# Transformer forward pass with several attention mixers and routed expert layers

A Trainium2 kernel in Tile, and a series of changes to it. Each change is traced through the code, then its result is given.

The kernel streams 2048-column weight tiles from HBM through a ring of `b8` slots, loaded on the SP queue by `Stream`, and keeps the 256 tokens of `x` in SBUF as two blocks of 128. In `moe` eight trips each serve two experts: `pair_prep` gathers the first 64 tokens of four experts with one-hot matmuls, `times` and `down` multiply by the streamed weights, and `PT` scatters the weighted result back into `x`. Blocks of 32 tokens beyond an expert's first 64 are processed by `extra`, under nested runtime conditions. TensorE accumulates in the PSUM pools `mm` and `aux`, four banks each, and ScalarE and VectorE evacuate them. The framework orders the accesses of different engines to a tile and gives each tile its pool slot at its first write.

## The inputs

The reference program's inputs, by name, type and shape:

~~~text
x: float32 [1, 256, 1024]
mem: float32 [1, 256, 1024]
g_mix: float32 [1, 1024]
w_in: float32 [1, 1024, 3840]
g_q: float32 [1, 64]
g_k: float32 [1, 64]
w_att_out: float32 [1, 512, 1024]
sgu_ln_g: float32 [1, 512]
sgu_ln_b: float32 [1, 512]
w_s: float32 [1, 4, 128, 128]
b_s: float32 [1, 4, 128]
w_sgu_out: float32 [1, 512, 1024]
w_out: float32 [1, 1024, 1024]
g_cross: float32 [1, 1024]
g_mem: float32 [1, 1024]
w_cq: float32 [1, 1024, 512]
w_ckv: float32 [1, 1024, 1024]
w_co: float32 [1, 512, 1024]
g_moe: float32 [1, 1024]
w_rg: float32 [1, 1024, 4]
b_rg: float32 [1, 4]
w_re: float32 [1, 1024, 16]
b_re: float32 [1, 16]
w_gate: float32 [1, 16, 1024, 512]
w_up: float32 [1, 16, 1024, 512]
w_down: float32 [1, 16, 512, 1024]
g_final: float32 [1024]
c_2: float32 [1, 1024]
positions_2: int32 [1, 256]
ada_w_2: float32 [2, 2, 1024, 3072]
ada_b_2: float32 [2, 2, 3072]
ln_g_2: float32 [2, 2, 1024]
ln_b_2: float32 [2, 2, 1024]
sb_w_in_2: float32 [1, 1024, 3072]
sb_w_out_2: float32 [1, 1024, 1024]
ret_w_in_2: float32 [1, 1024, 6144]
ret_gn_g_2: float32 [1, 2048]
ret_w_out_2: float32 [1, 2048, 1024]
router_w_2: float32 [1024, 16]
router_b_2: float32 [16]
moe_w_gate_2: float32 [2, 16, 1024, 512]
moe_w_up_2: float32 [2, 16, 1024, 512]
moe_w_down_2: float32 [2, 16, 512, 1024]
~~~

## The kernel

This version passes the check below. Parts that the changes do not touch are left out, as marked.

~~~python
from contextlib import ExitStack
import numpy as np
import concourse.bass as bass
from concourse import mybir
F32 = mybir.dt.float32
F32R = mybir.dt.float32r
I32 = mybir.dt.int32
AF = mybir.ActivationFunctionType
ALU = mybir.AluOpType
AX = mybir.AxisListType.X
PSUM = bass.MemoryType.PSUM
P = 128
D = 1024
EPS = 1e-6
LN_EPS = 1e-5
ALPHA = float((2 * 2) ** 0.25)
BIG = 1e30
XP, NX = 2, 4
DEPTH = 2
RING = 15
C_ID, C_TRI, C_NTRI, C_IOTA = 0, 128, 256, 384
C_SELA = 448
C_INVF = 449
C_COS, C_SIN = 450, 514
C_KEY16, C_KEY4 = 578, 594
C_ONE, C_NONE = 598, 599
C_SELW = 600
C_SELJ = 663
C_UNIT = 695
C_GRP = 711
NCST = 715
V_GMIX, V_GCROSS, V_GMEM, V_GMOE = 0, 8, 16, 24
V_C, V_GN, V_BS = 32, 40, 56
V_ADAB = 60
V_WR1, V_WR2 = 124, 380
V_B1, V_B2 = 636, 637
V_GF = 638
V_LNG, V_LNB = 646, 678
NVEC = 710
R_GFINAL, R_LNG, R_LNB, R_ADAG, R_SGU, R_MISC = 0, 2, 10, 18, 26, 28
M_GQ, M_GK = 0, 64
class Stream:
    def __init__(self, k, units, look):
        self.k, self.units, self.look = k, units, look
        self.tiles, self.ready, self.done, self.end = [], {}, 0, None
        self.of = {w: [i for i, u in enumerate(units) if (u[1] == "a") == w] for w in (False, True)}
    def load(self):
        i = len(self.tiles)
        t = self.k.b8(f"w{i}")
        self.k.nc.sync.dma_start(t[:], self.units[i][0])
        self.tiles.append(t)
    def fill(self, n, end=None):
        while len(self.tiles) - self.done < n and len(self.tiles) < (end or len(self.units)):
            self.load()
    def pop(self, ada):
        i = self.of[ada].pop(0)
        while len(self.tiles) <= i:
            self.load()
        self.done += 1
        if self.look:
            self.fill(self.look, self.end)
        return i
    def raw(self, ada=False):
        i = self.pop(ada)
        t = self.tiles[i]
        self.tiles[i] = None
        return t[:].rearrange("p (a b) -> p a b", a=4)
    def _split(self, i, h):
# ... lines 69 to 73 left out
        wh, wl = hl[:, 0:1024], hl[:, 1024:2048]
        k.nc.scalar.copy(wh, w)
        k.nc.vector.tensor_sub(wl, w, wh.bitcast(F32))
        self.ready[i, h] = hl
# ... lines 78 to 86 left out
    def halves(self):
        i = self.pop(False)
        assert self.units[i][1] == "d", (i, self.units[i])
        for h in range(2):
            if (i, h) not in self.ready:
                self._split(i, h)
            if h:
                self.split_ahead(DEPTH)
            else:
                if (i, 1) not in self.ready:
                    self._split(i, 1)
                self.split_ahead(DEPTH - 1)
            yield self.ready.pop((i, h))
class Kernel:
    def __init__(self, ctx, tc, ap, dbg=None, stop=None):
        self.tc, self.nc, self.ap, self.dbg, self.stop = tc, tc.nc, ap, dbg, stop
        mk = lambda name, bufs, **kw: ctx.enter_context(tc.tile_pool(name=name, bufs=bufs, **kw))
        self.p8 = mk("p8", 19)
        self.p4 = mk("p4", 4)
        self.p2 = mk("p2", 10)
        self.ps_ = mk("ps", 3)
        self.pc = mk("pc", 1)
        self.mmp = mk("mm", 4, space=PSUM)
        self.auxp = mk("aux", 4, space=PSUM)
        self.n = 0
    def nm(self, s):
        self.n += 1
        return f"{s}_{self.n}"
    def b8(self, name, dt=F32, shape=(P, 2048)):
        return self.p8.tile(list(shape), dt, tag="b8", name=self.nm(name))
    def b4(self, name, dt=F32, shape=(P, 1024)):
        return self.p4.tile(list(shape), dt, tag="b4", name=self.nm(name))
    def b2(self, name, dt=F32, shape=(P, 512)):
        return self.p2.tile(list(shape), dt, tag="b2", name=self.nm(name))
    def sm(self, name, shape, dt=F32, tag=None, bufs=None):
        w = int(np.prod(shape[1:]))
        w = 1 << (w - 1).bit_length()
        if tag is None:
            tag, bufs = f"s{w}", bufs or (12 if w <= 32 else 3)
        return self.ps_.tile(list(shape), dt, tag=tag, name=self.nm(name), bufs=bufs or 2)
    def keep(self, name, shape, dt=F32):
        return self.pc.tile(list(shape), dt, tag=name, name=name)
    def mm(self, name="mm"):
        return self.mmp.tile([P, 512], F32, tag="mm", name=self.nm(name))
    def aux(self, name="ax"):
        return self.auxp.tile([P, 512], F32, tag="ax", name=self.nm(name))
    def dump(self, name, ap):
        if self.dbg is not None and name in self.dbg:
            self.nc.gpsimd.dma_start(self.dbg[name], ap)
    def cst(self, a, n=1):
        return self.C[:, a : a + n]
    def vec(self, a, n=1):
        return self.V[:, a : a + n]
    def tables(self, name):
        self.tc.keep_in_program_order(self.nc.scalar.preload_act_table_set(name))
    def lnexp(self):
        self.tables("natural_log_exp_and_others")
    def rsqrt(self, ms, n, name):
# ... lines 145 to 147 left out
        self.tc.keep_in_program_order(nc.scalar.activation(y[:], ms, AF.Ln))
        nc.scalar.activation(y[:], y[:], AF.Exp, scale=-0.5)
        nc.vector.tensor_mul(t[:], y[:], y[:])
        nc.vector.tensor_mul(t[:], t[:], ms)
        nc.vector.tensor_scalar(t[:], t[:], -0.5, 1.5, ALU.mult, ALU.add)
        nc.vector.tensor_mul(y[:], y[:], t[:])
        return y
    def stats(self, x, name, st=None):
        nc = self.nc
        if st is None:
            st = self.new_stats(name)
            for t in range(2):
# ... lines 160 to 165 left out
    def new_stats(self, name):
        return self.sm(name + "s", [P, 4, 6], tag="st")
    def part_stats(self, x, st, t, n):
        self.nc.vector.bn_stats(st[:, 2 * t + n, :], x[:, t * D + n * 512 : t * D + (n + 1) * 512])
    def rms(self, x, name, st=None):
        nc = self.nc
        mv = self.stats(x, name, st)
        ms = self.sm(name + "q", [P, 2])
        nc.vector.tensor_mul(ms[:], mv[:, :, 0], mv[:, :, 0])
        nc.vector.scalar_tensor_tensor(ms[:], ms[:], EPS, mv[:, :, 1], ALU.add, ALU.add)
        return self.rsqrt(ms[:], 2, name)
    def normed(self, x, name, st=None, out=None):
        nc = self.nc
        r = self.rms(x, name, st)
        xn = self.b8(name + "n") if out is None else out
        for t in range(2):
            nc.vector.tensor_scalar(xn[:, t * D : (t + 1) * D], x[:, t * D : (t + 1) * D], r[:, t : t + 1], None, ALU.mult)
        return xn
    def rowbc(self, out, r, c0, n):
        r, c0 = r + c0 // 512, c0 % 512
        self.nc.tensor.matmul(out, self.C[:32, C_ID + r : C_ID + r + 1].to_broadcast([32, P]), self.rows[:, c0 : c0 + n], start=True, stop=True)
    def trans(self, src, name, nk, scale=None, shift=None, parts=True, full=False):
        nc = self.nc
        H = L = Y = None
        if parts:
            H = self.b8(name + "H", F32R, (P, nk, 256)) if nk > 4 else self.b4(name + "H", F32R, (P, nk, 256))
            L = self.b8(name + "L", F32R, (P, nk, 256)) if nk > 4 else self.b4(name + "L", F32R, (P, nk, 256))
        if full:
            Y = self.b8(name + "Y", F32, (P, nk, 256))
# ... lines 195 to 220 left out
    def do(self, gen):
        for _ in gen:
            pass
    def T(self, *a, **kw):
        self.do(self.trans(*a, **kw))
        return self.out
    def dense(self, H, L, nu, evac, k0=0, nk4=4, ncol=512, ps=None, begin=True, end=True):
        nc = self.nc
        if ps is None:
# ... lines 230 to 268 left out
    def setup(self):
# ... lines 270 to 282 left out
        nc.gpsimd.tensor_copy(self.tri[:, P:], self.cst(C_ONE).to_broadcast([P, P]))
    def softmax(self, ps, scale, name):
        nc = self.nc
        s3 = ps[:].rearrange("p (a b) -> p a b", a=2)
# ... lines 287 to 331 left out
        def ev_kv(t, ps):
            nc.scalar.copy(qk[:, t, 512:640], ps[:, 0:128])
            nc.vector.tensor_copy(v[:, t, :], ps[:, 128:256])
        self.do(self.dense(hH, hL, 1, ev_kv, nk4=8, ncol=256))
        def ev_q(t, ps):
            nc.scalar.copy(qk[:, t, 0:512], ps[:])
# ... lines 338 to 365 left out
        def ev_u(i):
            def f(t, ps):
                nc.scalar.activation(uv[:, i, t, :], ps[:], AF.Gelu_apprx_tanh)
            return f
# ... lines 370 to 388 left out
        def ev_g(i, n):
            def f(t, ps):
                nc.scalar.activation(sig[i][:, t * D + n * 512 : t * D + (n + 1) * 512], ps[:], AF.Tanh, scale=0.5)
            return f
        def gates():
            for i in range(2):
                for n in range(2):
                    yield from self.dense(hH, hL, 2, ev_g(i, n))
        fill = gates()
        def step(n=1):
            for _ in range(n):
                next(fill, None)
        aH = self.b4("aH", F32R, (P, 4, 256))
        aL = self.b4("aL", F32R, (P, 4, 256))
        def scores(c):
            sa, sb = self.aux("sa"), self.aux("sb")
            for qt in range(2):
                for i, s in enumerate((sa, sb)):
                    r = slice(64 * i, 64 * i + 64)
                    nc.tensor.matmul(s[:, qt * 256 : (qt + 1) * 256], qT[r, c, qt * P : (qt + 1) * P], qT[r, 4, :], start=True, stop=True, tile_position=(64 * i, 0))
            return [self.softmax(s, 0.125, "a") for s in (sa, sb)]
# ... lines 410 to 431 left out
        def ev_y(i, n):
            def f(t, ps):
                o = sig[i][:, t * D + n * 512 : t * D + (n + 1) * 512]
                nc.vector.scalar_tensor_tensor(o, o, 1.0, ps[:], ALU.add, ALU.mult)
                if i == 1:
                    a = sig[0][:, t * D + n * 512 : t * D + (n + 1) * 512]
                    nc.gpsimd.tensor_add(a, a, o)
            return f
# ... lines 440 to 449 left out
        def ev_x(n, st):
            def f(t, ps):
                o = x[:, t * D + n * 512 : t * D + (n + 1) * 512]
                nc.vector.tensor_add(o, o, ps[:])
                self.part_stats(x, st, t, n)
            return f
# ... lines 456 to 463 left out
        def ev_ck(j, ps):
            nc.vector.tensor_copy(ck[:, j, :], ps)
        def ev_cv(t, ps):
            nc.scalar.copy(cv[:, t, :], ps[:])
# ... lines 468 to 471 left out
        def ev_cq(j, ps):
            nc.scalar.copy(cq[:, j, :], ps)
# ... lines 474 to 477 left out
        def xscores(h):
            s = self.aux("xs")
            for qt in range(2):
                nc.tensor.matmul(s[:, qt * 256 : (qt + 1) * 256], cq[:, h, qt * P : (qt + 1) * P], ck[:, h, :], start=True, stop=True)
            return self.softmax(s, float(128 ** -0.5), "c")
# ... lines 483 to 537 left out
    def ada_init(self):
        nc = self.nc
        s = self.sm("sc", [P, 8])
        nc.scalar.activation(s[:], self.vec(V_C, 8), AF.Silu)
        self.sc = self.keep("sc32", [P, 8, 32])
        nc.vector.tensor_copy(self.sc[:], s[:].unsqueeze(2).to_broadcast([P, 8, 32]))
        self.ada, self.ada_open = {}, []
        self.ada_gen = self.ada_all()
# ... lines 546 to 560 left out
    def ada_post(self):
        nc = self.nc
        while self.ada_open:
            a, n, ps = self.ada_open.pop(0)
            tT = self.ada[a]
            part = self.b2("part")
            nc.scalar.copy(part[:], ps[:])
            del ps
            if n < 4:
                pt = self.aux("adt")
                for j in range(4):
                    nc.tensor.matmul(pt[:, j : j + 1], part[:, j * P : (j + 1) * P], self.cst(C_SELA), start=True, stop=True)
                b = self.vec(V_ADAB + a * 16 + n * 4, 4)
                o = tT[:, n * 4 : n * 4 + 4]
                if n < 2:
                    nc.vector.tensor_add(o, pt[:, :4], b)
                else:
                    nc.vector.scalar_tensor_tensor(o, pt[:, :4], 1.0, b, ALU.add, ALU.add)
                if n == 3:
                    if a:
                        q = self.sm("cmb", [P, 8])
                        nc.vector.tensor_mul(q[:], self.vec(V_LNB + 8 * (a - 1), 8), tT[:, 8:16])
                        nc.vector.tensor_add(tT[:, 0:8], tT[:, 0:8], q[:])
                    nc.vector.tensor_mul(tT[:, 8:16], tT[:, 8:16], self.vec(V_LNG + 8 * (a - 1) if a else V_GF, 8))
            else:
                pg = self.aux("adg")
                nc.tensor.matmul(pg[:32, :], self.sel(R_ADAG + 2 * a + n - 4), part[:], start=True, stop=True)
                nc.vector.tensor_add(self.rows[:], self.rows[:], pg[:32, :])
    def sel(self, r):
        return self.C[:, C_SELW + 31 - r : C_SELW + 63 - r]
# ... lines 591 to 600 left out
    def gate_row(self, a):
        return self.row_tile(R_ADAG + 2 * a, 1.0)
    def ada_step(self, n):
        for _ in range(n):
            next(self.ada_gen, None)
    def split_nat(self, x, name):
        nc = self.nc
        h, l = self.b8(name + "h", F32R), self.b8(name + "l", F32R)
        for t in range(2):
            s = slice(t * D, (t + 1) * D)
            nc.scalar.copy(h[:, s], x[:, s])
            nc.vector.tensor_sub(l[:, s], x[:, s], h[:, s].bitcast(F32))
        return h, l
# ... lines 614 to 685 left out
    def moe(self, xs, sc_v, sh_v, first, x, units, split_done=None, hook=None, st=None, tail=0, nada=(0, 0)):
        nc, tc, S = self.nc, self.tc, self.S
        gate = None
        S.look = 0
        S.fill(RING - 3 if first else RING - 2)
        col = lambda a: (lambda k: a[:, k : k + 1])
        self.ada_step(nada[0])
        _, _, Y = self.T(lambda t, k: xs[:, t * D + k * P : t * D + (k + 1) * P], "r", 8, scale=col(sc_v), shift=None if sh_v is None else col(sh_v), parts=False, full=True)
        self.ada_post()
        xh, xl = self.split_nat(xs, "xs")
        del xs
        v0, b0 = (V_WR1, V_B1) if first else (V_WR2, V_B2)
        ps, pl = self.aux("lp"), self.aux("lg")
        for r in range(2):
            for j in range(4):
                k = 4 * r + j
                nc.tensor.matmul(ps[32 * j : 32 * j + 32, :256], self.vec(v0 + 32 * k, 32), Y[:, k, :], start=(r == 0), stop=(r == 1), tile_position=(0, 32 * j))
        del Y
        part = self.b2("lpart", F32, (P, 256))
        nc.vector.tensor_scalar(part[:], ps[:, :256], self.vec(b0), None, ALU.add)
        for t in range(2):
            nc.tensor.matmul(pl[:, t * 32 : (t + 1) * 32], part[:, t * P : (t + 1) * P], self.cst(C_SELJ, 32), start=True, stop=True)
        S.fill(RING)
        self.ada_step(nada[1])
# ... lines 710 to 712 left out
        sel = next(r)
        pp = self.aux("pos")
        tri, ones = self.tri[:, :P], self.tri[:, P:]
        for o, ms in ((0, ((tri, 0),)), (16, ((tri, 1), (ones, 0))), (32, ((ones, 0), (ones, 1)))):
            for i, (m, t) in enumerate(ms):
                nc.tensor.matmul(pp[:, o : o + 16], m, sel[:, t, :], start=(i == 0), stop=(i == len(ms) - 1))
        pm = self.sm("pm", [P, 2, 16], tag="pm")
        nc.vector.scalar_tensor_tensor(pm[:], pp[:, 0:32].rearrange("p (t e) -> p t e", t=2), 1.0, sel[:].bitcast(F32), ALU.add, ALU.mult)
        nc.vector.tensor_scalar(pm[:], pm[:], -1.0, None, ALU.add)
        def dispatch(O, xts, px):
            n = len(xts)
            m, w = 4 // n, P * n
            for k0 in range(0, 8, m):
                ps = px(k0 // m)
                for c in range(m):
                    k = k0 + c
                    q = ps[:, c * w : (c + 1) * w]
                    for t in range(2):
                        ww = slice(t * D + k * P, t * D + (k + 1) * P)
                        nc.tensor.matmul(q, xh[:, ww], O[:, t, :], start=(t == 0), stop=False)
                        nc.tensor.matmul(q, xl[:, ww], O[:, t, :], start=False, stop=(t == 1))
                for i, xt in enumerate(xts):
                    xo = xt[:, k0 : k0 + m, :]
                    ip = ps[:].rearrange("p (c s) -> p c s", c=m)[:, :, i * P : (i + 1) * P]
                    nc.vector.tensor_mul(xo, ip, sc_v[:, k0 : k0 + m].unsqueeze(2).to_broadcast([P, m, P]))
                    if sh_v is not None:
                        nc.gpsimd.tensor_add(xo, xo, sh_v[:, k0 : k0 + m].unsqueeze(2).to_broadcast([P, m, P]))
        def prod(out, lhs, ws, c, start, stop):
            if len(ws) == 1:
                nc.tensor.matmul(out, lhs, ws[0][:, c, :], start=start, stop=stop)
                return
            for e in range(2):
                nc.tensor.matmul(out[64 * e : 64 * e + 64, :], lhs[:, 64 * e : 64 * e + 64], ws[e][:, c, :], start=start, stop=stop, tile_position=(0, 64 * e))
        def times(xt, get, ps):
            for kh in range(2):
                ws = get()
                for c in range(4):
                    k = kh * 4 + c
                    prod(ps[:], xt[:, k, :], ws, c, k == 0, k == 7)
                del ws
        def hidden(hid, pu, hT, ps):
            nc.vector.tensor_mul(hid[:], hid[:], pu[:])
            for c in range(4):
                nc.tensor.transpose(ps[:, c * P : (c + 1) * P], hid[:, c * P : (c + 1) * P], self.ident)
            nc.scalar.copy(hT[:], ps[:])
        def back(O, o0, PT, ps):
            for t in range(2):
                nc.tensor.transpose(ps[:, t * P : (t + 1) * P], O[:, t, o0 : o0 + P].bitcast(F32), self.ident)
            nc.scalar.copy(PT[:], ps[:, :256])
        def down(hT, get, w, PT, B, last=False):
            for n in range(2):
                ws = get()
                py = B["py"][n]
                for c in range(4):
                    prod(py[:], hT[:, c * P : (c + 1) * P], ws, c, c == 0, c == 3)
                del ws
            for n in range(2):
                py, yh, yl = B["py"][n], B["yh"][n], B["yl"][n]
                if gate is None:
                    nc.scalar.activation(yh[:], py[:], AF.Copy, scale=w)
                    nc.vector.scalar_tensor_tensor(yl[:], py[:], w, yh[:].bitcast(F32), ALU.mult, ALU.subtract)
                else:
                    y = B["y"]
                    nc.vector.scalar_tensor_tensor(y[:], py[:], w, gate[:, n * 512 : (n + 1) * 512], ALU.mult, ALU.mult)
                    nc.scalar.copy(yh[:], y[:])
                    nc.vector.tensor_sub(yl[:], y[:], yh[:].bitcast(F32))
                for t in range(2):
                    pc = self.aux("pc")
                    nc.tensor.matmul(pc[:], PT[:, t * P : (t + 1) * P], yh[:], start=True, stop=False)
                    nc.tensor.matmul(pc[:], PT[:, t * P : (t + 1) * P], yl[:], start=False, stop=True)
                    a = x[:, t * D + n * 512 : t * D + (n + 1) * 512]
                    nc.vector.tensor_add(a, a, pc[:])
                    if last:
                        self.part_stats(x, st, t, n)
        def tiles():
            return {
                "py": [self.mm("py") for _ in range(2)], "y": None if gate is None else self.b2("y"),
                "yh": [self.b2("yh", F32R) for _ in range(2)], "yl": [self.b2("yl", F32R) for _ in range(2)],
            }
        def pair_prep(p, cb):
            O = self.b2("O", F32R, (P, 2, 256))
            nc.vector.tensor_tensor(
                O[:].rearrange("p t (e s) -> p t e s", e=4), pm[:, :, 2 * p : 2 * p + 4].unsqueeze(3).to_broadcast([P, 2, 4, 64]),
                self.cst(C_IOTA, 64).unsqueeze(1).unsqueeze(1).to_broadcast([P, 2, 4, 64]), ALU.is_equal)
            xts = [self.b4("XT", F32, (P, 8, P)) for _ in range(2)]
            dispatch(O, xts, lambda k: self.aux("px"))
            return O, xts
        def slot_weights(p, O, cb):
            wsl, pw = self.sm("ws", [P, 2], tag="ws"), self.aux("pw")
            for i in range(2):
                for t in range(2):
                    nc.tensor.matmul(pw[:, i * 16 : (i + 1) * 16], O[:, t, i * P : (i + 1) * P].bitcast(F32), cb[:, t, :], start=(t == 0), stop=(t == 1))
            for i in range(2):
                c = i * 16 + 2 * (p + i)
                nc.vector.tensor_copy(wsl[:64, i : i + 1], pw[:64, c : c + 1])
                nc.vector.tensor_copy(wsl[64:, i : i + 1], pw[64:, c + 1 : c + 2])
            return wsl
        O, xts = pair_prep(0, None)
        cb = self.sm("cbk", [P, 2, 16], tag="cbk")
        nc.vector.tensor_copy(cb[:], next(r)[:])
        self.tables("silu_and_others")
        self.ada_post()
        need, base = self.sm("need", [P, 16], tag="need"), self.sm("base", [P, 16], tag="base")
        tot, ci = self.sm("nt", [P, 1]), self.sm("ci", [P, 1], I32, tag="ci")
        nc.vector.tensor_scalar(need[:], pp[:, 32:48], 64.5, None, ALU.is_gt)
        for i in range(1, 6):
            nc.vector.scalar_tensor_tensor(need[:], pp[:, 32:48], 64.5 + 32 * i, need[:], ALU.is_gt, ALU.add)
        nc.vector.tensor_reduce(tot[:], need[:], AX, ALU.add)
        nc.vector.tensor_copy(ci[:], tot[:])
        nc.vector.tensor_scalar(base[:], need[:], 0.0, 64.0, ALU.mult, ALU.add)
        X = dict(k=self.sm("xk", [P, 16], tag="xk"), oh=self.sm("xo", [P, 16], tag="xo"), m=self.sm("xm", [P, 8], tag="xm"), ui=self.sm("xu", [P, 1], I32, tag="xu"), q=self.sm("xq", [P, 2, 16], tag="xq"))
        def select():
            key, oh, m, q = X["k"], X["oh"], X["m"], X["q"]
            nc.vector.tensor_scalar(key[:], need[:], 0.5, None, ALU.is_gt)
            nc.vector.tensor_mul(key[:], key[:], self.cst(C_KEY16, 16))
            nc.vector.tensor_reduce(m[:, 0:1], key[:], AX, ALU.max)
            nc.vector.tensor_scalar(oh[:], key[:], m[:, 0:1], None, ALU.is_equal)
            nc.vector.tensor_mul(key[:], oh[:], self.cst(C_UNIT, 16))
            nc.vector.tensor_reduce(m[:, 1:2], key[:], AX, ALU.add)
            nc.vector.tensor_copy(X["ui"][:], m[:, 1:2])
# ... lines 833 to 837 left out
            nc.vector.tensor_scalar(m[:, 4:6], m[:, 4:6], m[:, 2:3], None, ALU.subtract)
            nc.vector.tensor_mul(q[:], cb[:], o2)
            nc.vector.tensor_reduce(m[:, 6:8], q[:], AX, ALU.add)
            nc.vector.tensor_sub(need[:], need[:], oh[:])
            nc.vector.scalar_tensor_tensor(base[:], oh[:], 32.0, base[:], ALU.mult, ALU.add)
        def extra():
            m, W, xt, O = X["m"], X["W"], X["xt"], X["O"]
            u = nc.values_load(X["ui"][0:1, 0:1], engines=[mybir.EngineType.SP], min_val=0, max_val=85)
            loads = iter(range(6))
            def get():
                i = next(loads)
                w = W[i % len(W)]
                nc.sync.dma_start(w[:], units[2 * i :][bass.ds(u, 1)].rearrange("a p c -> p (a c)"))
                return w[:].rearrange("p (a b) -> p a b", a=4)
            for t in range(2):
                nc.vector.tensor_tensor(O[:, t], m[:, 4 + t : 5 + t].unsqueeze(2).to_broadcast([P, 4, 32]), self.cst(C_IOTA, 32).unsqueeze(1).to_broadcast([P, 4, 32]), ALU.is_equal)
            of = [O[:, t].rearrange("p g s -> p (g s)") for t in range(2)]
            px, pw, pg, pu, py = X["px"], X["pw"], X["pg"], X["pu"], X["py"]
            for k in range(8):
                q = px[:, k * 32 : (k + 1) * 32]
                for t in range(2):
                    ww = slice(t * D + k * P, t * D + (k + 1) * P)
                    nc.tensor.matmul(q, xh[:, ww], O[:, t, 0, :], start=(t == 0), stop=False)
                    nc.tensor.matmul(q, xl[:, ww], O[:, t, 0, :], start=False, stop=(t == 1))
            nc.vector.tensor_mul(xt[:], px[:, :256].rearrange("p (c s) -> p c s", c=8), sc_v.unsqueeze(2).to_broadcast([P, 8, 32]))
            if sh_v is not None:
                nc.vector.tensor_add(xt[:], xt[:], sh_v.unsqueeze(2).to_broadcast([P, 8, 32]))
            for t in range(2):
                nc.tensor.matmul(pw[:, 0:1], of[t].bitcast(F32), m[:, 6 + t : 7 + t], start=(t == 0), stop=(t == 1))
            nc.vector.tensor_copy(m[:, 3:4], pw[:, 0:1])
            for ps in (pg, pu):
                for kh in range(2):
                    w = get()
                    for c in range(4):
                        k = kh * 4 + c
                        for j in range(4):
                            nc.tensor.matmul(ps[32 * j : 32 * j + 32, :P], xt[:, k, :], w[:, c, j * P : (j + 1) * P], start=(k == 0), stop=(k == 7), tile_position=(0, 32 * j))
            hid, hT, y, yh, yl = X["h"][:, 0, :], X["h"][:, 1, :], X["y"], X["yh"], X["yl"]
            PT = [X["PT"][i // 2][:, i % 2, :] for i in range(4)]
            nc.scalar.activation(hid, pg[:, :P], AF.Silu)
            for t in range(2):
                nc.tensor.transpose(pw[:, 128 * t : 128 * t + 128], of[t].bitcast(F32), self.ident)
            for i in range(4):
                if i % 2:
                    nc.scalar.activation(PT[i], pw[:, :256], AF.Copy, scale=self.cst(C_GRP + i))
                else:
                    nc.vector.tensor_scalar(PT[i], pw[:, :256], self.cst(C_GRP + i), None, ALU.mult)
            nc.vector.tensor_mul(hid, hid, pu[:, :P])
            nc.tensor.transpose(px[:, :P], hid, self.ident)
            nc.scalar.copy(hT, px[:, :P])
            ds = [get(), get()]
            for c in range(4):
                for i in range(4):
                    nc.tensor.matmul(py[32 * i : 32 * i + 32, :256], hT[:, 32 * c : 32 * c + 32], ds[i // 2][:, c, i % 2 * 256 : i % 2 * 256 + 256], start=(c == 0), stop=(c == 3), tile_position=(0, 32 * i))
            if gate is None:
                nc.vector.tensor_scalar(y[:], py[:, :256], m[:, 3:4], None, ALU.mult)
            else:
                for i in range(4):
                    r = slice(32 * i, 32 * i + 32)
                    nc.vector.scalar_tensor_tensor(y[r], py[r, :256], m[r, 3:4], gate[r, i * 256 : i * 256 + 256], ALU.mult, ALU.mult)
            nc.scalar.copy(yh[:], y[:])
            nc.vector.tensor_sub(yl[:], y[:], yh[:].bitcast(F32))
            for t in range(2):
                for n in range(2):
                    pc = (pg, pu, px, pw)[2 * t + n]
                    for i in (2 * n, 2 * n + 1):
                        o, a = pc[:, i % 2 * 256 : i % 2 * 256 + 256], PT[i][:, t * P : (t + 1) * P]
                        nc.tensor.matmul(o, a, yh[:], start=True, stop=False)
                        nc.tensor.matmul(o, a, yl[:], start=False, stop=True)
                    a = x[:, t * D + n * 512 : t * D + (n + 1) * 512]
                    nc.vector.tensor_add(a, a, pc[:])
        def extras():
            X.update(
                O=self.b2("Ox", F32R, (P, 2, 4, 32)), xt=self.b2("XTx", F32, (P, 8, 32)), px=self.aux("px"), pw=self.aux("pw"), pg=self.mm("pg"), pu=self.mm("pu"),
                py=self.mm("py"), h=self.b2("h", F32, (P, 2, P)), PT=[self.b2("PT", F32R, (P, 2, 256)) for _ in range(2)], y=self.b2("y", F32, (P, 256)),
                yh=self.b2("yh", F32R, (P, 256)), yl=self.b2("yl", F32R, (P, 256)), W=[self.b8("wx") for _ in range(NX)])
            more = nc.values_load(ci[0:1, 0:1], min_val=0, max_val=12)
            with ExitStack() as inner:
                for n in range(12):
                    inner.enter_context(tc.If(more > n))
                    extra()
                    if n < 11:
                        select()
            X.clear()
        select()
        two = lambda: (S.raw(), S.raw())
        S.end = S.of[False][95] + 1 + tail
        S.look = RING
        S.fill(RING, S.end)
        wsl = None
        for p in range(8):
            if p % 2 == 0:
                wsl = slot_weights(p, O, cb)
            pg, pu, hid, hT, PT = self.mm("pg"), self.mm("pu"), self.b2("hid"), self.b2("hT"), self.b2("PT", F32R, (P, 256))
            times(xts[p % 2], two, pg)
            nc.scalar.activation(hid[:], pg[:], AF.Silu)
            if p == 0 and split_done is not None:
                gate = split_done()
            if p == XP - 1:
                S.look = RING - NX
            times(xts[p % 2], two, pu)
            back(O, p % 2 * P, PT, self.aux("pP"))
            if p % 2 and p < 7:
                O, xts = pair_prep(p + 1, cb)
            hidden(hid, pu, hT, self.aux("ph"))
            del pg, pu, hid
            if p == 7:
                del xh, xl
                if hook is not None:
                    hook()
            down(hT, two, wsl[:, p % 2 : p % 2 + 1], PT, tiles(), p == 7)
            del hT, PT
            if p == XP - 1:
                extras()
                S.look = RING
                S.fill(RING, S.end)
        S.end, S.look = None, 0
    def norm2(self, x, st, name):
# ... lines 956 to 960 left out
        for t in range(2):
            o = x[:, t * D : (t + 1) * D]
            nc.vector.tensor_scalar(o, o, mv[:, t, 0:1], rs[:, t : t + 1], ALU.subtract, ALU.mult)
    def last_norm(self, x, st, g, b):
        nc = self.nc
# ... lines 966 to 969 left out
        off = self.sm("nlo", [P, 1])
        nc.vector.scalar_tensor_tensor(off[:], mv[:, 1, 0:1], -1.0, rs[:, 1:2], ALU.mult, ALU.mult)
        for t, n in ((1, 1), (0, 0), (0, 1), (1, 0)):
            c = slice(n * 512, (n + 1) * 512)
            o = x[:, t * D + n * 512 : t * D + (n + 1) * 512]
            if (t, n) == (1, 1):
                nc.scalar.activation(o, o, AF.Identity, bias=off[:], scale=rs[:, 1:2])
                nc.gpsimd.tensor_mul(o, o, g[:, c])
                nc.gpsimd.tensor_add(o, o, b[:, c])
            else:
                nc.vector.scalar_tensor_tensor(o, o, mv[:, t, 0:1], g[:, c], ALU.subtract, ALU.mult)
                nc.vector.scalar_tensor_tensor(o, o, rs[:, t : t + 1], b[:, c], ALU.mult, ALU.add)
            (nc.scalar if t else nc.sync).dma_start(self.ap["out"][t * P : (t + 1) * P, c], o)
    def affine(self, x, g, b, name):
        nc, pin = self.nc, self.tc.keep_in_program_order
        for t in range(2):
            o = x[:, t * D : (t + 1) * D]
            pin(nc.vector.scalar_tensor_tensor(o, o, ALPHA, g[:], ALU.mult, ALU.mult))
            if b is not None:
                pin(nc.vector.scalar_tensor_tensor(o, b[:], ALPHA, o, ALU.mult, ALU.add))
        self.dump(name, x[:])
    def residual(self, x, y, gate, t, n):
        nc = self.nc
        o = x[:, t * D + n * 512 : t * D + (n + 1) * 512]
        tmp = self.b2("rs")
        nc.vector.tensor_mul(tmp[:], y, gate[:, n * 512 : (n + 1) * 512])
        nc.vector.tensor_add(o, o, tmp[:])
    def stick(self, x, rows, gate):
        nc = self.nc
        tT = self.ada[0]
        hH, hL, _ = self.T(lambda t, k: x[:, t * D + k * P : t * D + (k + 1) * P], "b", 8, scale=lambda k: tT[:, 8 + k : 9 + k], shift=lambda k: tT[:, k : k + 1])
        self.ada_post()
        self.S.look = 7
        qT, kT, v = self.b8("qT", F32, (P, 8, 256)), self.b8("kT", F32, (P, 8, 256)), self.b8("v", F32, (P, 2, 1024))
        oH, oL = self.b8("oH", F32R, (P, 8, 256)), self.b8("oL", F32R, (P, 8, 256))
        def proj(i):
            def ev(dst, sc):
                def f(j, ps):
                    nc.scalar.activation(dst[:, i * 4 + j, :], ps, AF.Copy, scale=sc)
                return f
            def ev_v(t, ps):
                nc.vector.tensor_copy(v[:, t, i * 512 : (i + 1) * 512], ps[:])
            yield from self.denseT(hH, hL, 2, ev(qT, 0.125))
            yield from self.denseT(hH, hL, 2, ev(kT, 1.0))
            yield from self.dense(hH, hL, 2, ev_v)
        tri, ntri = self.cst(C_TRI, P), self.cst(C_NTRI, P)
        none_ = self.cst(C_NONE).to_broadcast([P, P])
        def zs(c):
            out = [self.aux("z0"), self.aux("z1")]
            for kt in range(2):
                q0 = kt * P
# ... lines 1021 to 1080 left out
        def ev_r(n):
            def f(t, ps):
                self.residual(x, ps[:], gate, t, n)
                self.part_stats(x, st, t, n)
            return f
        def half(i):
            for n in range(2):
                yield from self.dense(oH, oL, 1, ev_r(n), k0=4 * i, ps=ps[n], begin=(i == 0), end=(i == 1))
        fill = half(0)
        turn = iter(range(8))
        def s2():
            i = next(turn)
            if i & 2:
                self.ada_step(2)
                if i == 3:
                    self.ada_post()
            else:
                next(fill, None)
# ... lines 1099 to 1106 left out
    def angles(self):
# ... lines 1108 to 1122 left out
        M = 12582912.0
# ... lines 1124 to 1139 left out
    def retain(self, x, rows):
# ... lines 1141 to 1171 left out
                def ev(t, ps, n=n):
                    nc.scalar.copy(vv[:, t, n * 512 : (n + 1) * 512], ps[:])
# ... lines 1174 to 1215 left out
        def s1():
            for _ in range(3):
                next(fill, None)
# ... lines 1219 to 1222 left out
                def ev(t, ps, n=n):
                    sg = self.b2("sg")
                    nc.scalar.activation(sg[:], ps[:], AF.Silu)
                    q = o[t][:, n * 512 : (n + 1) * 512]
                    nc.gpsimd.tensor_mul(q, q, sg[:])
# ... lines 1228 to 1253 left out
        TH, TL = [], []
        for b in range(2):
            H, L, _ = self.T(lambda t, k: o[t][:, b * D + k * P : b * D + (k + 1) * P], "q", 8, scale=lambda k: self.vec(V_GN + b * 8 + k))
# ... lines 1257 to 1261 left out
            def __init__(self, ts):
                self.ts = ts
            def __getitem__(self, key):
                a, k, b = key
                return self.ts[k // 8][a, k % 8, b]
        st = self.new_stats("n2")
        def ev_r(n):
            def f(t, ps):
                self.residual(x, ps[:], gate, t, n)
                self.part_stats(x, st, t, n)
            return f
        for n in range(2):
            self.S.look = 8 + 3 * n
            self.do(self.dense(Cat(TH), Cat(TL), 4, ev_r(n)))
        return st, [g2, b2]
    def run(self):
        nc, ap = self.nc, self.ap
# ... lines 1279 to 1288 left out
        def rows1():
            held["r"], held["g"] = [self.row_tile(R_GFINAL)], self.gate_row(0)
        sx, st = st, self.new_stats("xf")
        self.moe(self.normed(x, "xm", sx), self.vec(V_GMOE, 8), None, True, x, ap["e1"], hook=rows1, st=st, tail=6, nada=(4, 4))
        self.dump("x_moe1", x[:])
        self.lnexp()
# ... lines 1295 to 1297 left out
        for i in range(2):
            self.lnexp()
            self.norm2(x, st, f"n{2 * i}")
            def done():
                nonlocal g, b
                self.affine(x, g, b, f"x_mix{i}")
                g = b = None
                if i == 0:
                    self.tabs = self.angles()
                return self.gate_row(2 * i + 1)
            def rows2():
                held["r"] = [self.row_tile(R_LNG + 4 * i + 2), self.row_tile(R_LNB + 4 * i + 2)]
            st = self.new_stats("xe")
            self.moe(x, self.ada[2 * i + 1][:, 8:16], self.ada[2 * i + 1][:, 0:8], False, x, ap[f"e{2 + i}"], split_done=done, hook=rows2, st=st, tail=0 if i else 8, nada=(4, 0 if i else 4))
            self.lnexp()
            if i == 0:
# ... lines 1314 to 1317 left out
def _dense_units(W):
    K, N = W.shape
    return W.reshape(K // 512, 4, P, N // 512, 512).transpose(3, 0, 2, 1, 4).reshape(-1, P, 2048)
def _expert_units(G, U, Dn):
    def gu(W):
        return W.reshape(8, 2, 2, 4, P, 512).transpose(0, 2, 1, 4, 3, 5).reshape(8, 4, P, 2048)
    d = Dn.reshape(8, 2, 4, P, 2, 512).transpose(0, 4, 1, 3, 2, 5).reshape(8, 4, P, 2048)
    return np.concatenate([gu(G), gu(U), d], axis=1).reshape(96, P, 2048)
def _col(v):
    return v.reshape(-1, P).T
def constants():
    c = np.zeros((P, NCST), np.float32)
    i = np.arange(P)
    c[:, C_ID : C_ID + P] = np.eye(P)
    c[:, C_TRI : C_TRI + P] = i[:, None] < i[None, :]
    c[:, C_NTRI : C_NTRI + P] = -(i[:, None] >= i[None, :]).astype(np.float32)
    c[:, C_IOTA : C_IOTA + 64] = np.arange(64)
    c[:, C_SELJ : C_SELJ + 32] = i[:, None] % 32 == np.arange(32)
    c[:, C_GRP : C_GRP + 4] = i[:, None] // 32 == np.arange(4)
    c[:, C_UNIT : C_UNIT + 16] = np.arange(16) // 2 * 12 + np.arange(16) % 2
    c[0::32, C_SELA] = 1.0
    c[0::32, C_SELW + 31] = 1.0
    inv = 1.0 / (10000.0 ** (np.arange(0, P, 2, dtype=np.float32) / np.float32(P)))
    c[:, C_INVF] = np.tile(inv.astype(np.float32), 2)
    rows = 256 // 64
    rid = np.repeat(np.arange(rows), 64).astype(np.float32)
    cid = np.tile(np.arange(64), rows).astype(np.float32)
    fr = (10000.0 ** (-np.arange(16, dtype=np.float32) / 16)).astype(np.float32)
    ang = np.concatenate([rid[:, None] * fr, cid[:, None] * fr], axis=-1).astype(np.float32)
    for t in range(2):
        c[:, C_COS + 32 * t : C_COS + 32 * t + 32] = np.cos(ang[t * P : (t + 1) * P].astype(np.float64))
        c[:, C_SIN + 32 * t : C_SIN + 32 * t + 32] = np.sin(ang[t * P : (t + 1) * P].astype(np.float64))
    c[:, C_KEY16 : C_KEY16 + 16] = 16 - np.arange(16)
    c[:, C_KEY4 : C_KEY4 + 4] = 4 - np.arange(4)
    c[:, C_ONE] = 1.0
    c[:, C_NONE] = -1.0
    lg = np.log(1.0 - np.exp2(-5.0 - np.arange(8)))
    d = np.arange(256)[None, :] - i[:, None]
    dec = np.where(d[:, None, :] >= 0, np.exp(np.maximum(d, 0)[:, None, :] * lg[None, :, None]), 0.0) * P ** -0.5
    return c, np.ascontiguousarray(dec.astype(np.float32).reshape(P, 2048))
def layout(a):
    f = lambda n: np.asarray(a[n])
    cst, decay = constants()
    perm = np.concatenate([np.arange(0, 64, 2), np.arange(1, 64, 2)])
    W = f("w_in")[0]
    heads = [0, 4, 1, 5, 2, 6, 3, 7]
    qc = np.concatenate([h * 64 + perm for h in heads])
    kc = 512 + np.concatenate([h * 64 + perm for h in range(2)])
    vc = np.arange(640, 768)
    kv = W[:, np.concatenate([kc, vc])].reshape(8, P, 256).transpose(1, 0, 2).reshape(1, P, 2048)
    ckv = f("w_ckv")[0]
# ... lines 1369 to 1378 left out
    rw = f("ret_w_in_2")[0]
    rp = np.concatenate([np.concatenate([h * P + 64 * ab + np.arange(64) for h in (2 * c, 2 * c + 1)]) for c in range(4) for ab in range(2)])
    rq, rk, rv, rg = rw[:, :D][:, rp], rw[:, D : 2 * D][:, rp], rw[:, 2 * D : 4 * D], rw[:, 4 * D :]
    s3 = np.concatenate([_dense_units(m) for i in range(2) for m in (rq[:, 512 * i : 512 * i + 512], rk[:, 512 * i : 512 * i + 512], rv[:, D * i : D * i + D])] + [_dense_units(rg), _dense_units(f("ret_w_out_2")[0])])
    ins = {
        "x": f("x")[0], "mem": f("mem")[0], "cst": cst, "decay": decay,
        "pos": np.broadcast_to(f("positions_2")[0][None, :], (P, 256)),
        "w1": d1, "wa": ada, "w2": s2, "w3": s3,
# ... lines 1387 to 1420 left out
    def take(name, n, kind="d"):
        p = pos.get(name, 0)
        plan.extend((name, i, kind) for i in range(p, p + n))
        pos[name] = p + n
# ... lines 1425 to 1449 left out
def build(tc, ap, dbg=None):
    with ExitStack() as ctx:
        k = Kernel(ctx, tc, ap, dbg)
        k.run()
        return k
def kernel(**inputs):
# ... lines 1456 to 1460 left out
    ap = {n: nc.dram_tensor(n, a.shape, mybir.dt.from_np(a.dtype), kind="ExternalInput").ap() for n, a in arrays.items()}
    ap["out"] = nc.dram_tensor("out", (256, D), F32, kind="ExternalOutput").ap()
# ... lines 1463 to 1468 left out
~~~

## The check

Each version is built for the chip and then run in the instruction-level simulator with its race detector on. The run must end, and the outputs must be finite and agree with the reference within bounds. A version can fail by a data race (a PSUM bank conflict among them), a semaphore race, a deadlock, NaN or inf, wrong values, a read of memory that it has not written, or a refusal by the build. The simulator fills memory that was never written with NaN and refuses most reads of bytes that still belong to an earlier tile. Tile gives a tile its slot at its first write; tiles of one tag take their slots in the order in which the code first writes them, while other ready work may be reordered; a deadlock over slots is found when the kernel is built.

## Change 1, to the kernel above

~~~diff
--- before.py
+++ after.py
@@ -937,8 +937,6 @@
                 S.look = RING - NX
             times(xts[p % 2], two, pu)
             back(O, p % 2 * P, PT, self.aux("pP"))
-            if p % 2 and p < 7:
-                O, xts = pair_prep(p + 1, cb)
             hidden(hid, pu, hT, self.aux("ph"))
             del pg, pu, hid
             if p == 7:
~~~

The change removes the call of `pair_prep` for the next pair at odd `p`, leaving only the `pair_prep(0, None)` ahead of the loop. Two things are to be checked: whether `O` and `xts` hold, at each `p`, the tokens of the experts whose weights `times` reads, and whether `slot_weights` takes from `pw` the `cb` columns that match the columns of `O`.

`pair_prep(0, None)` builds `O` from `pm[:, :, 2 * p : 2 * p + 4]`: experts 0 to 3, 64 slots each. `dispatch` gathers their tokens into two `xts` of 128 slots, two experts per tile. The loop has eight trips, and each pops 12 units, so trip `p` multiplies by the weights of experts 2p and 2p + 1. After the deletion no line of the loop assigns `O` or `xts`. From trip 2 on, the weights of experts 4 to 15 meet tokens gathered for experts 0 to 3.

`slot_weights` runs at every even `p` and copies column `c = i * 16 + 2 * (p + i)` of `pw`. At p = 2 those are `cb` columns 4 to 7, while the columns of `O` still belong to experts 0 to 3. `back` forms `PT` from the same `O`, so `down` can add only to those tokens' rows of `x`. `base` starts at 64, so `extra` does not cover the missing first 64 tokens either. A first-64 token of experts 4 to 15 that experts 0 to 3 did not gather never has its product added to `x`, and the output is wrong.

Verdict: it gives wrong values.

Result: the version gave wrong values.

~~~text
output 0 (1, 256, 1024): relative error 3.688e-01 (under 2e-2 is asked for); farthest at (0, 0, 295): -2.6928887367248535 for 0.5964699387550354
~~~

## Change 2, to the kernel above

This one passes the check and is taken as given; later changes start from it.

~~~diff
--- before.py
+++ after.py
@@ -15,20 +15,20 @@
 LN_EPS = 1e-5
 ALPHA = float((2 * 2) ** 0.25)
 BIG = 1e30
-XP, NX = 2, 4
+XP, NX = 5, 4
 DEPTH = 2
 RING = 15
 C_ID, C_TRI, C_NTRI, C_IOTA = 0, 128, 256, 384
-C_SELA = 448
-C_INVF = 449
-C_COS, C_SIN = 450, 514
-C_KEY16, C_KEY4 = 578, 594
-C_ONE, C_NONE = 598, 599
-C_SELW = 600
-C_SELJ = 663
-C_UNIT = 695
-C_GRP = 711
-NCST = 715
+C_SELA = 644
+C_INVF = 645
+C_COS, C_SIN = 646, 710
+C_KEY16, C_KEY4 = 774, 790
+C_ONE, C_NONE = 794, 795
+C_SELW = 796
+C_SELJ = 859
+C_UNIT = 891
+C_GRP = 907
+NCST = 911
 V_GMIX, V_GCROSS, V_GMEM, V_GMOE = 0, 8, 16, 24
 V_C, V_GN, V_BS = 32, 40, 56
 V_ADAB = 60
@@ -101,9 +101,9 @@
     def __init__(self, ctx, tc, ap, dbg=None, stop=None):
         self.tc, self.nc, self.ap, self.dbg, self.stop = tc, tc.nc, ap, dbg, stop
         mk = lambda name, bufs, **kw: ctx.enter_context(tc.tile_pool(name=name, bufs=bufs, **kw))
-        self.p8 = mk("p8", 19)
+        self.p8 = mk("p8", 18)
         self.p4 = mk("p4", 4)
-        self.p2 = mk("p2", 10)
+        self.p2 = mk("p2", 12)
         self.ps_ = mk("ps", 3)
         self.pc = mk("pc", 1)
         self.mmp = mk("mm", 4, space=PSUM)
@@ -766,8 +766,7 @@
                 for c in range(4):
                     prod(py[:], hT[:, c * P : (c + 1) * P], ws, c, c == 0, c == 3)
                 del ws
-            for n in range(2):
-                py, yh, yl = B["py"][n], B["yh"][n], B["yl"][n]
+                yh, yl = B["yh"][n], B["yl"][n]
                 if gate is None:
                     nc.scalar.activation(yh[:], py[:], AF.Copy, scale=w)
                     nc.vector.scalar_tensor_tensor(yl[:], py[:], w, yh[:].bitcast(F32), ALU.mult, ALU.subtract)
@@ -777,7 +776,7 @@
                     nc.scalar.copy(yh[:], y[:])
                     nc.vector.tensor_sub(yl[:], y[:], yh[:].bitcast(F32))
                 for t in range(2):
-                    pc = self.aux("pc")
+                    pc = B["pc"]
                     nc.tensor.matmul(pc[:], PT[:, t * P : (t + 1) * P], yh[:], start=True, stop=False)
                     nc.tensor.matmul(pc[:], PT[:, t * P : (t + 1) * P], yl[:], start=False, stop=True)
                     a = x[:, t * D + n * 512 : t * D + (n + 1) * 512]
@@ -786,7 +785,7 @@
                         self.part_stats(x, st, t, n)
         def tiles():
             return {
-                "py": [self.mm("py") for _ in range(2)], "y": None if gate is None else self.b2("y"),
+                "py": [self.mm("py") for _ in range(2)], "pc": self.mm("pc"), "y": None if gate is None else self.b2("y"),
                 "yh": [self.b2("yh", F32R) for _ in range(2)], "yl": [self.b2("yl", F32R) for _ in range(2)],
             }
         def pair_prep(p, cb):
@@ -927,6 +926,8 @@
         wsl = None
         for p in range(8):
             if p % 2 == 0:
+                if p:
+                    O, xts = pair_prep(p, cb)
                 wsl = slot_weights(p, O, cb)
             pg, pu, hid, hT, PT = self.mm("pg"), self.mm("pu"), self.b2("hid"), self.b2("hT"), self.b2("PT", F32R, (P, 256))
             times(xts[p % 2], two, pg)
@@ -937,8 +938,6 @@
                 S.look = RING - NX
             times(xts[p % 2], two, pu)
             back(O, p % 2 * P, PT, self.aux("pP"))
-            if p % 2 and p < 7:
-                O, xts = pair_prep(p + 1, cb)
             hidden(hid, pu, hT, self.aux("ph"))
             del pg, pu, hid
             if p == 7:
@@ -1331,7 +1330,7 @@
     c[:, C_ID : C_ID + P] = np.eye(P)
     c[:, C_TRI : C_TRI + P] = i[:, None] < i[None, :]
     c[:, C_NTRI : C_NTRI + P] = -(i[:, None] >= i[None, :]).astype(np.float32)
-    c[:, C_IOTA : C_IOTA + 64] = np.arange(64)
+    c[:, C_IOTA : C_IOTA + 128] = np.arange(128)
     c[:, C_SELJ : C_SELJ + 32] = i[:, None] % 32 == np.arange(32)
     c[:, C_GRP : C_GRP + 4] = i[:, None] // 32 == np.arange(4)
     c[:, C_UNIT : C_UNIT + 16] = np.arange(16) // 2 * 12 + np.arange(16) % 2
~~~

## Change 3, on top of change 2

~~~diff
--- before.py
+++ after.py
@@ -1332,7 +1332,6 @@
     c[:, C_NTRI : C_NTRI + P] = -(i[:, None] >= i[None, :]).astype(np.float32)
     c[:, C_IOTA : C_IOTA + 128] = np.arange(128)
     c[:, C_SELJ : C_SELJ + 32] = i[:, None] % 32 == np.arange(32)
-    c[:, C_GRP : C_GRP + 4] = i[:, None] // 32 == np.arange(4)
     c[:, C_UNIT : C_UNIT + 16] = np.arange(16) // 2 * 12 + np.arange(16) % 2
     c[0::32, C_SELA] = 1.0
     c[0::32, C_SELW + 31] = 1.0
~~~

The change deletes the line of `constants()` that fills the four columns at `C_GRP`, while the kernel's code stays as it was. Two things are to be checked: whether the columns that `extra` reads through `self.cst(C_GRP + i)` hold the mask of group `i`, and whether each `PT[i]` carries its group's rows of `yh` and `yl` back into `x`.

`constants()` starts from `np.zeros((P, NCST), np.float32)`, and each group of columns is filled by its own line. `C_GRP` is 907; the neighbouring `C_UNIT` fill covers 891 to 906. With the line gone nothing writes columns 907 to 910, so they are 0.0 on all 128 partitions instead of 1.0 on partitions 32i to 32i + 31. `extra` uses them as per-partition factors, `scale=self.cst(C_GRP + i)` on ScalarE for odd `i` and `ALU.mult` on VectorE for even `i`. All four `PT[i]` become zero.

Each `PT[i]` slice is the operand `a` of `nc.tensor.matmul(o, a, yh[:], start=True, stop=False)` and of the `yl` matmul after it. Zero against finite values leaves 0.0 in all 512 columns of `pc`, and `nc.vector.tensor_add(a, a, pc[:])` leaves `x` unchanged. `pair_prep` compares with slots 0 to 63 only, and `base` starts at 64, so `extra` alone serves an expert's tokens past the first 64. Those tokens lose that expert's product. Everything stays finite and ordered, but the values are wrong.

Verdict: it gives wrong values.

Result: the version gave wrong values.

~~~text
output 0 (1, 256, 1024): relative error 3.095e-02 (under 2e-2 is asked for); farthest at (0, 248, 624): 0.17030704021453857 for -0.6989420056343079
~~~

## Change 4, on top of change 2

~~~diff
--- before.py
+++ after.py
@@ -27,8 +27,7 @@
 C_SELW = 796
 C_SELJ = 859
 C_UNIT = 891
-C_GRP = 907
-NCST = 911
+NCST = 907
 V_GMIX, V_GCROSS, V_GMEM, V_GMOE = 0, 8, 16, 24
 V_C, V_GN, V_BS = 32, 40, 56
 V_ADAB = 60
@@ -871,19 +870,14 @@
                         k = kh * 4 + c
                         for j in range(4):
                             nc.tensor.matmul(ps[32 * j : 32 * j + 32, :P], xt[:, k, :], w[:, c, j * P : (j + 1) * P], start=(k == 0), stop=(k == 7), tile_position=(0, 32 * j))
-            hid, hT, y, yh, yl = X["h"][:, 0, :], X["h"][:, 1, :], X["y"], X["yh"], X["yl"]
-            PT = [X["PT"][i // 2][:, i % 2, :] for i in range(4)]
-            nc.scalar.activation(hid, pg[:, :P], AF.Silu)
+            hid, hT, PT, y, yh, yl = X["hid"], X["hT"], X["PT"], X["y"], X["yh"], X["yl"]
+            nc.scalar.activation(hid[:], pg[:, :P], AF.Silu)
             for t in range(2):
                 nc.tensor.transpose(pw[:, 128 * t : 128 * t + 128], of[t].bitcast(F32), self.ident)
-            for i in range(4):
-                if i % 2:
-                    nc.scalar.activation(PT[i], pw[:, :256], AF.Copy, scale=self.cst(C_GRP + i))
-                else:
-                    nc.vector.tensor_scalar(PT[i], pw[:, :256], self.cst(C_GRP + i), None, ALU.mult)
-            nc.vector.tensor_mul(hid, hid, pu[:, :P])
-            nc.tensor.transpose(px[:, :P], hid, self.ident)
-            nc.scalar.copy(hT, px[:, :P])
+            nc.scalar.copy(PT[:], pw[:, :256])
+            nc.vector.tensor_mul(hid[:], hid[:], pu[:, :P])
+            nc.tensor.transpose(px[:, :P], hid[:], self.ident)
+            nc.scalar.copy(hT[:], px[:, :P])
             ds = [get(), get()]
             for c in range(4):
                 for i in range(4):
@@ -900,15 +894,16 @@
                 for n in range(2):
                     pc = (pg, pu, px, pw)[2 * t + n]
                     for i in (2 * n, 2 * n + 1):
-                        o, a = pc[:, i % 2 * 256 : i % 2 * 256 + 256], PT[i][:, t * P : (t + 1) * P]
-                        nc.tensor.matmul(o, a, yh[:], start=True, stop=False)
-                        nc.tensor.matmul(o, a, yl[:], start=False, stop=True)
+                        r = slice(32 * i, 32 * i + 32)
+                        o = pc[:, i % 2 * 256 : i % 2 * 256 + 256]
+                        nc.tensor.matmul(o, PT[r, t * P : (t + 1) * P], yh[r], start=True, stop=False, tile_position=(32 * i, 0))
+                        nc.tensor.matmul(o, PT[r, t * P : (t + 1) * P], yl[r], start=False, stop=True, tile_position=(32 * i, 0))
                     a = x[:, t * D + n * 512 : t * D + (n + 1) * 512]
                     nc.vector.tensor_add(a, a, pc[:])
         def extras():
             X.update(
                 O=self.b2("Ox", F32R, (P, 2, 4, 32)), xt=self.b2("XTx", F32, (P, 8, 32)), px=self.aux("px"), pw=self.aux("pw"), pg=self.mm("pg"), pu=self.mm("pu"),
-                py=self.mm("py"), h=self.b2("h", F32, (P, 2, P)), PT=[self.b2("PT", F32R, (P, 2, 256)) for _ in range(2)], y=self.b2("y", F32, (P, 256)),
+                py=self.mm("py"), hid=self.b2("hid", F32, (P, P)), hT=self.b2("hT", F32, (P, P)), PT=self.b2("PT", F32R, (P, 256)), y=self.b2("y", F32, (P, 256)),
                 yh=self.b2("yh", F32R, (P, 256)), yl=self.b2("yl", F32R, (P, 256)), W=[self.b8("wx") for _ in range(NX)])
             more = nc.values_load(ci[0:1, 0:1], min_val=0, max_val=12)
             with ExitStack() as inner:
@@ -1332,7 +1327,6 @@
     c[:, C_NTRI : C_NTRI + P] = -(i[:, None] >= i[None, :]).astype(np.float32)
     c[:, C_IOTA : C_IOTA + 128] = np.arange(128)
     c[:, C_SELJ : C_SELJ + 32] = i[:, None] % 32 == np.arange(32)
-    c[:, C_GRP : C_GRP + 4] = i[:, None] // 32 == np.arange(4)
     c[:, C_UNIT : C_UNIT + 16] = np.arange(16) // 2 * 12 + np.arange(16) % 2
     c[0::32, C_SELA] = 1.0
     c[0::32, C_SELW + 31] = 1.0
~~~

The change drops the `C_GRP` masks and, in `extra`, replaces four masked `PT` copies with one whose 32-partition slices feed matmuls at `tile_position=(32 * i, 0)`; `h` becomes `hid` and `hT`. Two things are to be checked: whether matmuls from different row tiles into one `pc` bank keep each other's sums intact, and whether `PT[r]`, `yh[r]` and `yl[r]` hold the same group's slots.

For t = 0 and n = 0, `pc` is `pg`, one [P, 512] fp32 tile and so one 2 KiB bank. The loop visits i = 0 and i = 1, which write columns 0 to 255 and 256 to 511 of it. Their stationary operands `PT[r, ...]` start at partitions 0 and 32, with `tile_position` (0, 0) and (32, 0), and each output spans all 128 partitions. The Trainium skill, "PSUM — Partial Sum Buffer", says that different row tiles cannot access one bank at the same time and that software must order them; disjoint columns do not help. Its page "TensorE: Matmul & The Clock Gate" has such matmuls running concurrently, about 4 ns apart. The `yl` matmul of i = 0 is followed directly by the `yh` matmul of i = 1, whose operands are ready, so no wait separates them. Two PE writes race in the bank of `pg`.

`of[t]` repeats the 32 slots in four groups, so row 32i + s of `PT` is slot s. `py` rows 32i to 32i + 31 hold the same slots for column block i. The operands match; the unordered writes break it.

Verdict: it fails with a data race.

Result: the version failed with a data race.

~~~text
PsumBankConflict: PSUM bank conflict (core 0): PE WRITE(pg_1129_8033) and the earlier PE WRITE(pg_1129_8033) both use PSUM bank 0, partitions 0-31, and nothing orders them: the earlier instruction is PE instruction #3219 and engine PE is only synchronized with PE instructions through #3214. PSUM collision: two Tensor Engine matmuls from different row tiles (stationary operands at SBUF partitions 0 and 32, tiling mode 32x128) write the same PSUM bank quadrant (partitions 0-127 and 0-127) without ordering. The PE array runs different row tiles of one tiling mode concurrently; on trn2 this is NRT error 1004 (PSUM_COLLISION) at 4 or more fp32 columns per matmul and silently wrong sums at 1-2 columns. Order the two with a semaphore wait, or put them on different banks. (neuron-cc's scheduler fences such pairs, in a pass concourse does not run; Tile serializes the accesses to each PSUM bank.)
[cut]
~~~
